# A change to a kernel

A Trainium2 kernel in raw Bass. Each change is traced through the code before it is run; then its result is given, and at the end why.

## The inputs

From the reference program:

~~~python
D_MODEL = 1024
BATCH = 1
SEQ = 256
DEPTH = 1
DEC_BATCH = 8
DEC_SEQ = 8
PAST_LEN = 1024
PAGE_SIZE = 128
HEAD_DIM = 64
A_Q_HEADS = D_MODEL // HEAD_DIM
A_KV_HEADS = A_Q_HEADS // 4
A_GROUP = A_Q_HEADS // A_KV_HEADS
WINDOW = 128
R_HEADS = 8
R_DK = D_MODEL // (2 * R_HEADS)
R_DV = D_MODEL // R_HEADS
R_CHUNK = 128
ROPE_BASE = 10000.0
C_CHUNK = 128
C_GROUPS = 8
C_GROUP_WIDTH = D_MODEL // C_GROUPS
N_EXPERTS = 32
TOP_K = 4
D_FF = D_MODEL
SWIGLU_LIMIT = 7.0
SWIGLU_ALPHA = 1.702
MOE_BLOCK = 128
EPS = 1e-6
IN_SPLITS = (A_Q_HEADS * HEAD_DIM, A_KV_HEADS * HEAD_DIM, A_KV_HEADS * HEAD_DIM,
             R_HEADS * R_DK, R_HEADS * R_DK, R_HEADS * R_DV, R_HEADS * R_DV,
             D_MODEL, D_MODEL, 3 * D_MODEL)
kernel_name = 'hybrid_swa_retention_gmlp_moe_step'
_drawn_inputs = setup_inputs
def setup_inputs(seed: int = 0) -> dict:
    key = jax.random.key(seed)
    ks = iter(jax.random.split(key, 40))
    def nrm(shape, scale):
        return jax.random.normal(next(ks), shape, jnp.float32) * scale
    D = D_MODEL
    w_buf = min(WINDOW, PAST_LEN)
    d_in = sum(IN_SPLITS)
    return {
        'x_prompt': nrm((BATCH, SEQ, D), 1.0),
        'x_sample': nrm((DEC_BATCH, DEC_SEQ, D), 1.0),
        'c_prompt': nrm((BATCH, D), 1.0),
        'c_sample': nrm((DEC_BATCH, D), 1.0),
        'cache_attn_k': nrm((DEPTH, DEC_BATCH, w_buf, A_KV_HEADS, HEAD_DIM), 1.0),
        'cache_attn_v': nrm((DEPTH, DEC_BATCH, w_buf, A_KV_HEADS, HEAD_DIM), 1.0),
        'state_retention': nrm((DEPTH, DEC_BATCH, R_HEADS, R_DK, R_DV), 0.5),
        'ln_mix_g': 1.0 + nrm((DEPTH, D), 0.02),
        'ln_ffn_g': 1.0 + nrm((DEPTH, D), 0.02),
        'w_ada': nrm((DEPTH, D, 6 * D), 0.5 * D ** -0.5),
        'b_ada': nrm((DEPTH, 6 * D), 0.02),
        'w_in': nrm((DEPTH, D, d_in), D ** -0.5),
        'b_gate': nrm((DEPTH, 3 * D), 0.1),
        'q_norm_g': 1.0 + nrm((DEPTH, HEAD_DIM), 0.02),
        'k_norm_g': 1.0 + nrm((DEPTH, HEAD_DIM), 0.02),
        'attn_sinks': nrm((DEPTH, A_Q_HEADS), 0.5),
        'ret_norm_g': 1.0 + nrm((DEPTH, D), 0.02),
        'gm_ln_g': 1.0 + nrm((DEPTH, D), 0.02),
        'gm_ln_b': nrm((DEPTH, D), 0.02),
        'gm_ws': nrm((DEPTH, C_GROUPS, C_CHUNK, C_CHUNK), C_CHUNK ** -0.5),
        'gm_bs': 1.0 + nrm((DEPTH, C_GROUPS, C_CHUNK), 0.02),
        'w_out': nrm((DEPTH, D, D), D ** -0.5),
        'router_w': nrm((DEPTH, D, N_EXPERTS), D ** -0.5),
        'router_b': nrm((DEPTH, N_EXPERTS), 0.01),
        'moe_w1': nrm((DEPTH, N_EXPERTS, D, 2 * D_FF), D ** -0.5),
        'moe_b1': nrm((DEPTH, N_EXPERTS, 2 * D_FF), 0.01),
        'moe_w2': nrm((DEPTH, N_EXPERTS, D_FF, D), D_FF ** -0.5),
        'moe_b2': nrm((DEPTH, N_EXPERTS, D), 0.01),
    }
def setup_inputs(seed=0):
    import zlib
    import numpy as np
    out = dict(_drawn_inputs(seed))
    spreads = {}
    factors = {'cache_attn_k': 2.859,
     'ln_ffn_g': 3.441,
     'b_gate': 4.664,
     'q_norm_g': 21.714,
     'k_norm_g': 8.02,
     'attn_sinks': 200.0,
     'ret_norm_g': 7.629,
     'gm_ln_g': 24.006,
     'gm_ln_b': 24.16,
     'gm_bs': 8.0,
     'router_b': 7.165,
     'moe_b1': 8.0,
     'moe_b2': 64.0}
    for name, (base, spread) in spreads.items():
        noise = np.random.default_rng([zlib.crc32(name.encode()), seed]).standard_normal(out[name].shape)
        drawn = base * np.exp(spread * noise) if base else spread * noise
        out[name] = jnp.asarray(drawn.astype(out[name].dtype))
    for name, factor in factors.items():
        out[name] = (out[name] * factor).astype(out[name].dtype)
    return out
~~~

## The kernel

This version passes the check below. Parts that the changes do not touch are left out, as marked.

~~~python
import numpy as np
import concourse.bass as bass
from concourse import mybir
from concourse.alu_op_type import AluOpType as ALU
ACT = mybir.ActivationFunctionType
AX = mybir.AxisListType
FP32 = mybir.dt.float32
I32 = mybir.dt.int32
U32 = mybir.dt.uint32
BF16 = mybir.dt.bfloat16
P = 128
D = 1024
KD = D // P
HALF = 512
BATCH_S, STEPS = 8, 8
SEQ = 256
TOKENS = SEQ + BATCH_S * STEPS
ROWS = [P, P, TOKENS - 2 * P]
# ... lines 19 to 22 left out
NEXP, TOPK = 32, 4
LIMIT = 7.0
PAST = 1024
EPS = 1e-6
# ... lines 27 to 30 left out
ADA_UNITS, IN_UNITS, OUT_UNITS = 12, 19, 2
# ... lines 32 to 43 left out
MAX_BLOCKS = 64
# ... lines 45 to 63 left out
HALVES = ["s0", "s1", "p0", "p1"]
# ... lines 65 to 93 left out
def build(nc, ctx, ins, outs):
    def sb(name, shape, dt=FP32):
        return ctx.enter_context(nc.sbuf_tensor(name, shape, dt))
    def sem(name):
        return ctx.enter_context(nc.semaphore(name))
    ring = sb("ring", [P, SLOTS, 4096])
    xT = sb("xT", [P, KD, TOKENS])
    R = sb("R", [P, 3, D])
    T = sb("T", [P, 3, D])
    U = sb("U", [P, 3, D])
    V = sb("V", [P, 3, D])
    W = sb("W", [P, 3, D])
# ... lines 106 to 110 left out
    stat = sb("stat", [P, 96])
# ... lines 112 to 115 left out
    ps = ctx.enter_context(nc.psum_tensor("ps", [P, 8, HALF], FP32))
# ... lines 117 to 142 left out
    gains = {"s": (U[0:64, 1, :], 64), "p": (U[:, 0, :], P)}
# ... lines 144 to 179 left out
    gateT = cut(2560, 3 * P)
    y_blk = cut(2944, HALF)
# ... lines 182 to 186 left out
    b1_parts = consts[:, FIRST_CONSTS:FIRST_CONSTS + D].bitcast(BF16)
    b1_whole, b1_rest = V[:, 1, :], U[:, 2, :]
    passed = cut(4736, 2, NEXP)
    hot = cut(3456, 3, TOPK * NEXP)
    hot_gate = cut(3968, 3, TOPK * NEXP)
    top = cut(4480, 3, 8)
    top_at = cut(4512, 3, 8)
    top_gate = cut(4544, 3, TOPK)
# ... lines 195 to 200 stand in the diff
    aux_used = [sem(f"aux_used{i}") for i in range(AUX_BANKS)]
    unit_used, c_in, x_in, consts_in, params_in, mod_bias_in = map(sem, (
        "unit_used", "c_in", "x_in", "consts_in", "params_in", "mod_bias_in"))
    ln_mix_in, gm_in, gate_bias_in, ret_gain_in, ln_ffn_in, x_again_in = map(sem, (
        "ln_mix_in", "gm_in", "gate_bias_in", "ret_gain_in", "ln_ffn_in", "x_again_in"))
    router_in, b2_in, stored, kv_stored, gmlp_stored, retention_stored = map(sem, (
        "router_in", "b2_in", "stored", "kv_stored", "gmlp_stored", "retention_stored"))
    stat_clean, ga_used, gmlp_merged, scaled, merged, silu_done = map(sem, (
        "stat_clean", "ga_used", "gmlp_merged", "scaled", "merged", "silu_done"))
    squared, mean_sq, sqrt_done, select_in, tr_ready, xT_ready = map(sem, (
        "squared", "mean_sq", "sqrt_done", "select_in", "tr_ready", "xT_ready"))
    z_ready, z_used, gates_ready, diag_ready, aux_ready, dve_step = map(sem, (
        "z_ready", "z_used", "gates_ready", "diag_ready", "aux_ready", "dve_step"))
    cv_ready, mixw_ready, gate_biased, gate_ready, roped, state_ready = map(sem, (
        "cv_ready", "mixw_ready", "gate_biased", "gate_ready", "roped", "state_ready"))
    kd_ready, head_centred, head_squared, silu_scaled, new_state, state_stored = map(sem, (
        "kd_ready", "head_centred", "head_squared", "silu_scaled", "new_state", "state_stored"))
    gate2_ready, gate2_taken, y_clean, sum_clean, qk_normed, max_ready = map(sem, (
        "gate2_ready", "gate2_taken", "y_clean", "sum_clean", "qk_normed", "max_ready"))
    exp_done, probs_ready, x1_ready, top_ready, top_exp, routed = map(sem, (
        "exp_done", "probs_ready", "x1_ready", "top_ready", "top_exp", "routed"))
    table_ready, picked, gates_picked, gathered, xg_ready, g_cut_ready = map(sem, (
        "table_ready", "picked", "gates_picked", "gathered", "xg_ready", "g_cut_ready"))
    g_act_ready, act_ready, actT_done, actT_ready, gateT_done, gateT_ready = map(sem, (
        "g_act_ready", "act_ready", "actT_done", "actT_ready", "gateT_done", "gateT_ready"))
    y_ready, added, final_ready, moe_step, scattered, xg_rows = map(sem, (
        "y_ready", "added", "final_ready", "moe_step", "scattered", "xg_rows"))
    turned, b1_in, b1_split, expert_picked = map(sem, (
        "turned", "b1_in", "b1_split", "expert_picked"))
    block = ctx.enter_context(nc.Block())
    def aux_bank(name):
        return ps[:, AUX_FIRST + AUX_AT[name] % AUX_BANKS, :]
    def aux_filled(eng, name):
        eng.wait_ge(aux_ready, AUX_AT[name] + 1)
    def aux_taken(eng, name):
        n = AUX_AT[name]
        eng.wait_ge(aux_used[n % AUX_BANKS], n // AUX_BANKS + 1)
    def used(name):
        return aux_used[AUX_AT[name] % AUX_BANKS]
# ... lines 240 to 244 left out
            eng.wait_ge(aux_ready, AUX_AT[f"ada{n}"] + 1)
        else:
            eng.wait_ge(z_ready, 3 * (n + 1))
    def z_banks(idx):
# ... lines 249 to 257 stand in the diff
            if u >= DENSE_SLOTS:
                unit_consumed(sp, u - DENSE_SLOTS)
            sp.dma_start(ring[:, u % DENSE_SLOTS, :], ins["w_dense"][u, :, :]).then_inc(unit_in[u % DENSE_SLOTS], 16)
        sp.dma_start(silu_c, ins["c"]).then_inc(c_in, 16)
        load_unit(0)
        for j in range(4):
            sp.dma_start(mod_bias[32 * j:32 * j + 32], ins["b_ada"][j].partition_broadcast(32)).then_inc(mod_bias_in, 16)
        load_unit(1)
        sp.dma_start(R[:, 0:2, :], ins["x_prompt"].rearrange("(t p) d -> p t d", p=P)).then_inc(x_in, 16)
        sp.dma_start(R[0:64, 2, :], ins["x_sample"]).then_inc(x_in, 16)
        sp.dma_start(consts[:, 0:FIRST_CONSTS], ins["consts"][:, 0:FIRST_CONSTS]).then_inc(select_in, 16)
        sp.dma_start(ln_gain, ins["ln_mix_g"].partition_broadcast(P)).then_inc(ln_mix_in, 16)
# ... lines 270 to 272 left out
        sp.dma_start(consts[:, FIRST_CONSTS:], ins["consts"][:, FIRST_CONSTS:]).then_inc(consts_in, 16)
        for u in range(5, DENSE_UNITS):
            load_unit(u)
        for j in (0, 3, 4, 5, 1, 2):
            if j < DENSE_SLOTS:
                unit_consumed(sp, DENSE_UNITS - DENSE_SLOTS + j)
            elif j == DENSE_SLOTS:
                sp.wait_ge(merged, 3)
            sp.dma_start(ring[:, j, :], ins["w_moe"][0, j, :, :]).then_inc(unit_in[j], 16)
        sp.wait_ge(table_ready, 1)
        with sp.Fori(1, NEXP) as e:
            before = sp.value_load(table_i[0:1, bass.ds(MAX_BLOCKS + 1 + e, 1)], min_val=1, max_val=MAX_BLOCKS)
# ... lines 285 to 294 stand in the diff
        sp.wait_ge(state_stored, 16 * BATCH_S)
    @block.gpsimd
    def _(pool):
        aux_filled(pool, "ada0")
# ... lines 299 to 306 left out
        pool.dma_start(outs["prompt_k"], V[:, 1, 0:256]).then_inc(kv_stored, 16)
        pool.dma_start(outs["prompt_v"], V[:, 1, 256:512]).then_inc(kv_stored, 16)
        pool.dma_start(outs["sample_k"], V[0:64, 2, 0:256]).then_inc(kv_stored, 16)
        pool.dma_start(outs["sample_v"], V[0:64, 2, 256:512]).then_inc(kv_stored, 16)
        for b in range(2, BATCH_S):
            aux_filled(pool, f"pv2{b - 2}")
            load_cache(b)
        aux_filled(pool, "oback1")
# ... lines 315 to 320 left out
        def add_gate_bias(buf, half, chunk, n):
            pool.wait_ge(gate_bias_in, 16 * n)
            pool.wait_ge(z_used, 4 * (chunk + 1))
            for t, r in enumerate(ROWS):
                v = buf[0:r, t, HALF * half:HALF * half + HALF]
                nc.gpsimd.tensor_tensor(v, v, gate_bias[0:r], ALU.add).then_inc(gate_biased, 1)
# ... lines 327 to 339 left out
        pool.wait_ge(z_used, 4 * (GA1 + 1))
        for t, r in enumerate(ROWS):
            nc.gpsimd.tensor_tensor(XG[0:r, t, :], XG[0:r, t, :], gate_bias_a[0:r], ALU.add).then_inc(gate_biased, 1)
        pool.wait_ge(cv_ready, 3)
        pool.dma_start(outs["sample_gmlp_v"], XC[0:64, 2, :]).then_inc(gmlp_stored, 16)
# ... lines 345 to 350 left out
        for b in range(BATCH_S):
# ... lines 352 to 358 left out
            nc.gpsimd.tensor_scalar(kd[0:64], XQK[0:64, 2, HALF:D], const("of_batch")[0:64, b:b + 1], None, ALU.mult).then_inc(kd_ready, 1)
            if b >= 1:
                pool.wait_ge(new_state, 2 * b)
                pool.dma_start(outs["sample_retention"][b - 1].rearrange("h d e -> d h e"),
                               V[0:64, 2, :].rearrange("p (h e) -> p h e", h=RH)).then_inc(state_stored, 16)
            if b == 2:
                pool.wait_ge(z_used, 4 * (RG1 + 1))
# ... lines 366 to 374 left out
        pool.dma_start(outs["sample_retention"][BATCH_S - 1].rearrange("h d e -> d h e"),
                       V[0:64, 2, :].rearrange("p (h e) -> p h e", h=RH)).then_inc(state_stored, 16)
        pool.dma_start(outs["prompt_retention"].rearrange("h d e -> d h e"), state[0:64]).then_inc(retention_stored, 16)
        pool.dma_start(ln_ffn, ins["ln_ffn_g"].partition_broadcast(P)).then_inc(ln_ffn_in, 16)
        pool.wait_ge(gmlp_merged, 3)
        pool.dma_start(R[:, 0:2, :], ins["x_prompt"].rearrange("(t p) d -> p t d", p=P)).then_inc(x_again_in, 16)
        pool.dma_start(R[0:64, 2, :], ins["x_sample"]).then_inc(x_again_in, 16)
        pool.wait_ge(merged, 3)
        pool.dma_start(router_w, ins["router_w"]).then_inc(router_in, 16)
# ... lines 384 to 388 left out
        for half in range(2):
# ... lines 390 to 392 left out
            parts = b1_parts[:, D * half:D * half + D]
# ... lines 394 to 397 left out
            split(nc.gpsimd.tensor_tensor(b1_rest[64:96], b1_rest[64:96], parts[64:96], ALU.subtract))
            split(nc.gpsimd.tensor_copy(parts[64:96], b1_rest[64:96]))
        pool.wait_ge(retention_stored, 16)
        nc.gpsimd.memset(y_blk, 0.0).then_inc(y_clean, 1)
# ... lines 402 to 408 stand in the diff
        A = nc.scalar.activation
        def sqrt_of(cols, n, r=P):
            act.wait_ge(mean_sq, n)
            A(cols, cols, ACT.Sqrt).then_inc(sqrt_done, 1)
        def take_transposed(n, parts, first=0, last=5):
            for q in range(first, last):
                t, k0, nk = parts[q]
                act.wait_ge(tr_ready, 5 * n + q + 1)
                r = ROWS[t]
                A(xT[:, k0:k0 + nk, t * P:t * P + r], ps[:, TR_BANKS[q], :].rearrange("p (k m) -> p k m", m=r), ACT.Copy).then_inc(xT_ready, 1)
        into = {AQ0: (R, 0, ACT.Copy), AQ1: (R, HALF, ACT.Copy), AKV: (V, 0, ACT.Copy),
                CU0: (W, 0, ACT.Gelu_apprx_tanh), CU1: (W, HALF, ACT.Gelu_apprx_tanh),
                CV0: (XC, 0, ACT.Gelu_apprx_tanh), CV1: (XC, HALF, ACT.Gelu_apprx_tanh),
                RQ: (XQK, 0, ACT.Copy), RK: (XQK, HALF, ACT.Copy), RV0: (XV, 0, ACT.Copy), RV1: (XV, HALF, ACT.Copy),
                GA0: (XG, 0, ACT.Copy), GA1: (XG, HALF, ACT.Copy), GC0: (R, 0, ACT.Copy), GC1: (R, HALF, ACT.Copy),
                RG0: (XG, 0, ACT.Silu), RG1: (XG, HALF, ACT.Silu), GB0: (XC, 0, ACT.Copy), GB1: (XC, HALF, ACT.Copy),
                IN_UNITS: (W, 0, ACT.Copy), IN_UNITS + 1: (W, HALF, ACT.Copy)}
        z_pieces = iter(range(3 * (IN_UNITS + OUT_UNITS)))
        def take_pieces(count):
            for _ in range(count):
# ... lines 429 to 435 left out
                for src, tile, c, w in z_banks(idx):
                    if tile == t:
                        act.wait_ge(z_ready, n + 1)
                        A(buf[0:ROWS[t], t, c0 + c:c0 + c + w], src, func).then_inc(z_used, 1)
        def gate(buf, biased, per_tile):
            for t, r in enumerate(ROWS):
                act.wait_ge(gate_biased, biased + t + 1)
                A(buf[0:r, t, :], buf[0:r, t, :], ACT.Sigmoid).then_inc(gate_ready, 1)
        act.wait_ge(c_in, 16)
        A(silu_c, silu_c, ACT.Silu).then_inc(silu_done, 1)
        act.wait_ge(x_in, 32)
        act.wait_ge(stat_clean, 1)
        for t in (2, 0, 1):
            A(W[0:ROWS[t], t, :], R[0:ROWS[t], t, :], ACT.Square, accum_out=stat[0:ROWS[t], t:t + 1]).then_inc(squared, 1)
# ... lines 450 to 457 left out
        def take_kT(t):
            name = f"kT{t}"
            aux_filled(act, name)
            A(kTa[0:64, :, t * P:t * P + ROWS[t]], aux_bank(name)[0:64, 0:4 * ROWS[t]].rearrange("p (h m) -> p h m", h=4), ACT.Copy).then_inc(used(name), 1)
        def take_qT(t):
            n = 2 if t == 2 else 4
            for q in range(n):
# ... lines 465 to 473 left out
                A(dst, src, ACT.Copy, scale=param("q_gain")[0:64]).then_inc(used(name), 1)
        softmaxes = [0]
        def softmax(count, width):
# ... lines 477 to 480 left out
            A(stat[:, 56:56 + count], stat[:, 60:60 + count], ACT.Exp).then_inc(exp_done, 1)
        for t in range(3):
            take_kT(t)
        for t in range(2):
            take_qT(t)
            for g in range(KVH):
                softmax(4, P * (t + 1))
                take_pieces(2)
                for k in range(t + 1):
                    name = f"pT{t}{g}{k}"
                    aux_filled(act, name)
                    A(pT[:, k, :], aux_bank(name), ACT.Copy).then_inc(used(name), 1)
        take_qT(2)
        for b in range(BATCH_S):
# ... lines 495 to 499 left out
            A(pT[:, 0, 0:P], aux_bank(name)[:, 0:P], ACT.Copy).then_inc(used(name), 1)
            name = f"pv2{b}"
            aux_filled(act, name)
            A(oT[0:64, :, b * STEPS:(b + 1) * STEPS], aux_bank(name)[0:64, 0:P].rearrange("p (h t) -> p h t", h=QH), ACT.Copy).then_inc(used(name), 1)
        for h in range(2):
            name = f"oback{h}"
            aux_filled(act, name)
            A(T[0:64, 2, HALF * h:HALF * h + HALF], aux_bank(name)[0:64], ACT.Copy).then_inc(used(name), 1)
# ... lines 508 to 510 left out
        for t in range(2):
            for h in range(2):
                for src, dst in (("rqT", rqT), ("rkT", rkT)):
                    name = f"{src}{t}{h}"
                    aux_filled(act, name)
                    A(dst[0:64, 4 * h:4 * h + 4, :], aux_bank(name)[0:64].rearrange("p (h m) -> p h m", h=4), ACT.Copy).then_inc(used(name), 1)
                take_pieces(2)
                name = f"ro{t}{h}"
                aux_filled(act, name)
                A(U[:, t, HALF * h:HALF * h + HALF], aux_bank(name), ACT.Copy).then_inc(used(name), 1)
        for name, dst in (("rqT2", rqT), ("rkT2", rkT)):
            aux_filled(act, name)
            A(dst[0:64, :, 0:64], aux_bank(name)[0:64].rearrange("p (h m) -> p h m", h=8), ACT.Copy).then_inc(used(name), 1)
        take_pieces(2)
        aux_filled(act, "ro2")
        A(ro_s, aux_bank("ro2"), ACT.Copy).then_inc(used("ro2"), 1)
        gate(R, 6, 1)
        def square_heads(t):
            act.wait_ge(head_centred, t + 1)
            if t:
                act.wait_ge(mean_sq, 8 + t)
            A(squares[0:ROWS[t]], U[0:ROWS[t], t, :], ACT.Square).then_inc(head_squared, 1)
            sqrt_of(stat[:, 16:24], 9 + t)
        for b in range(BATCH_S):
            take_pieces(SAMPLE_PIECES[b])
            if b in (1, 3):
                square_heads(b // 2)
        gate(XC, 12, 1)
        for h in range(2):
            name = f"rback{h}"
# ... lines 541 to 547 stand in the diff
                name = f"g1{s}{h}"
# ... lines 549 to 561 stand in the diff
            act.wait_ge(gate2_ready, bank + 1)
            A(V[0:rows, t, HALF * (bank % 2):HALF * (bank % 2) + HALF], ps[0:rows, bank, :], ACT.Copy).then_inc(gate2_taken, 1)
        def take_gathered(i):
            act.wait_ge(gathered, i)
            A(xg_s, ps[:, 3, :], ACT.Copy).then_inc(xg_rows, 1)
        def take_turned(i):
            act.wait_ge(turned, i)
            A(xgT, ps[:, 3, :].rearrange("p (c a s) -> p c a s", c=4, a=2), ACT.Copy).then_inc(xg_ready, 1)
        take_gathered(1)
        take_turned(1)
        aux_filled(act, "gT")
        A(gateT[:, 0:TOKENS], aux_bank("gT")[:, 0:TOKENS], ACT.Copy).then_inc(used("gT"), 1)
# ... lines 574 to 577 left out
        n_blocks = act.value_load(table_i[0:1, MAX_BLOCKS:MAX_BLOCKS + 1], min_val=NEXP, max_val=MAX_BLOCKS - 1)
        with act.Fori(1, n_blocks + 1) as i:
            act.wait_ge(g_cut_ready, i)
            A(g_act, g_cut, ACT.Gelu_apprx_sigmoid).then_inc(g_act_ready, 1)
            take_gathered(i + 1)
            act.wait_ge(actT_done, i)
            A(actT, ps[:, 4, :].rearrange("p (c a s) -> p c a s", c=4, a=2), ACT.Copy).then_inc(actT_ready, 1)
            act.wait_ge(gateT_done, i)
            act.wait_ge(scattered, 3 * i)
            A(gateT[:, 0:TOKENS], ps[:, 5, 0:TOKENS], ACT.Copy).then_inc(gateT_ready, 1)
            take_turned(i + 1)
            act.wait_ge(unit_used, EXPERT_UNITS * i + 5)
            A(y_blk, ps[:, 2, :], ACT.Copy).then_inc(y_ready, 1)
    @block.vector
    def _(dve):
        X = nc.vector
        counts = {}
        def done(ins, signal=dve_step):
            counts[signal.name] = counts.get(signal.name, 0) + 1
            ins.then_inc(signal, 1)
            dve.wait_ge(signal, counts[signal.name])
        def rows(v, r, *shape):
            return v[0:r].to_broadcast([r, *shape])
        done(X.memset(stat[:, :], 1.0), stat_clean)
        def add_ada_bias(n):
# ... lines 603 to 612 stand in the diff
                    name = f"gain{n}{s}{h}"
                    cols = slice(HALF * h, HALF * h + HALF)
                    aux_filled(dve, name)
                    X.scalar_tensor_tensor(out=out[:, cols], in0=aux_bank(name)[0:r], scalar=1.0, in1=gain[0:r, cols],
# ... lines 617 to 630 stand in the diff
                    r = ROWS[t]
                    ins = X.tensor_tensor(T[0:r, t, cols], W[0:r, t, cols], aux_bank(name)[0:r], ALU.add)
                    if t == tiles[-1]:
                        ins.then_inc(used(name), 1)
                    else:
                        done(ins)
        dve.wait_ge(mod_bias_in, 64)
# ... lines 638 to 650 stand in the diff
        def head_rms(x, cols, scale, eps, n):
            r, heads, _ = x.shape
            sq = T[0:r, 1, 0:heads * HD].rearrange("p (h e) -> p h e", h=heads)
            done(X.tensor_tensor(sq, x, x, ALU.mult))
            done(X.tensor_reduce(cols[0:r], sq, AX.X, ALU.add))
            done(X.tensor_scalar(cols[0:r], cols[0:r], scale, eps, ALU.mult, ALU.add), mean_sq)
            dve.wait_ge(sqrt_done, n)
            done(X.reciprocal(cols[0:r], cols[0:r]))
            done(X.tensor_tensor(x, x, cols[0:r].unsqueeze(2).to_broadcast([r, heads, HD]), ALU.mult))
        for t, r in enumerate(ROWS):
            dve.wait_ge(z_used, 4 * AQ1 + (1, 2, 4)[t])
            head_rms(R[0:r, t, :].rearrange("p (h e) -> p h e", h=QH), stat[:, 24:40], 1.0, HD * EPS, 2 + t)
        for t, r in enumerate(ROWS):
            dve.wait_ge(z_used, 4 * AKV + (1, 2, 4)[t])
            head_rms(V[0:r, t, 0:256].rearrange("p (h e) -> p h e", h=KVH), stat[:, 40:44], 1.0 / HD, EPS, 5 + t)
            done(X.tensor_tensor(V[0:r, t, 0:256], V[0:r, t, 0:256], param("k_gain")[0:r], ALU.mult), qk_normed)
# ... lines 667 to 669 left out
        def softmax(count, width, sink, ada=None):
            softmaxes[0] += 1
            done(X.tensor_reduce(stat[:, 60:60 + count], probs[:, 0:count, 0:width], AX.X, ALU.max))
            done(X.tensor_tensor(stat[:, 60:60 + count], stat[:, 60:60 + count], sink, ALU.max))
            done(X.tensor_scalar(stat[:, 48:48 + count], stat[:, 60:60 + count], -1.0, None, ALU.mult))
# ... lines 675 to 683 left out
        for t in range(2):
            for g in range(KVH):
                if t == 0:
                    name = f"sc0{g}0"
                    aux_filled(dve, name)
                    X.tensor_tensor(probs[:, :, 0:P], aux_bank(name).rearrange("p (h k) -> p h k", h=4),
                                    window[:, P:2 * P].unsqueeze(1).to_broadcast([P, 4, P]), ALU.add).then_inc(used(name), 1)
                    aux_taken(dve, name)
                else:
                    for k in range(2):
                        name = f"sc1{g}{k}"
                        aux_filled(dve, name)
                        X.tensor_tensor(probs[:, 2 * k:2 * k + 2, :], aux_bank(name).rearrange("p (h k) -> p h k", h=2),
                                        window.unsqueeze(1).to_broadcast([P, 2, 2 * P]), ALU.add).then_inc(used(name), 1)
# ... lines 698 to 701 left out
                X.tensor_copy(T[:, t, 256 * g:256 * g + 256], aux_bank(name)[:, 0:256]).then_inc(used(name), 1)
                aux_taken(dve, name)
        for b in range(BATCH_S):
# ... lines 705 to 707 left out
            X.tensor_tensor(probs[:, 0, P:192], aux_bank(name)[:, P:192], new_mask[:, b, :], ALU.add).then_inc(used(name), 1)
            aux_taken(dve, name)
            softmax(1, 192, param("sink_rows"))
        def mix(t):
            r = ROWS[t]
            bias = param("mix_bias_s" if t == 2 else "mix_bias")
            for h in range(2):
# ... lines 715 to 717 left out
                X.tensor_tensor(tmp.rearrange("p (g c) -> p g c", g=4), aux_bank(name)[0:r].rearrange("p (g c) -> p g c", g=4),
                                bias[0:r, 4 * h:4 * h + 4].unsqueeze(2).to_broadcast([r, 4, 128]), ALU.add).then_inc(used(name), 1)
# ... lines 720 to 739 left out
        dve.wait_ge(z_used, 4 * (CV1 + 1))
# ... lines 741 to 748 left out
        dve.wait_ge(z_used, 4 * (RK + 1))
# ... lines 750 to 765 left out
        for t in range(2):
            for h in range(2):
                name = f"ra{t}{h}"
                aux_filled(dve, name)
                X.tensor_tensor(ra[:, h, :].rearrange("p (h m) -> p h m", h=4), aux_bank(name).rearrange("p (h m) -> p h m", h=4), causal4, ALU.mult).then_inc(used(name), 1)
            for h in range(2):
# ... lines 772 to 776 left out
                if t == 0:
                    X.tensor_tensor(st, src, dec, ALU.mult).then_inc(used(name), 1)
                else:
                    X.tensor_tensor(st, src, st, ALU.add).then_inc(used(name), 1)
# ... lines 781 to 783 left out
        X.tensor_tensor(ra[0:64, 0, :].rearrange("p (h m) -> p h m", h=8), aux_bank("ra2")[0:64].rearrange("p (h m) -> p h m", h=8),
                        const("blockcausal")[0:64].unsqueeze(1).to_broadcast([64, 8, 64]), ALU.mult).then_inc(used("ra2"), 1)
# ... lines 786 to 807 left out
        for b in range(BATCH_S):
# ... lines 809 to 813 left out
            X.tensor_tensor(mine, aux_bank(name)[:, 0:64].rearrange("p (h t) -> p h t", h=RH), mine, ALU.add).then_inc(used(name), 1)
            for h in range(2):
# ... lines 816 to 819 left out
                X.tensor_tensor(new, aux_bank(name)[0:64], st, ALU.add).then_inc(used(name), 1)
# ... lines 821 to 831 left out
        def merge_retention(t):
            r = ROWS[t]
            dve.wait_ge(gate_ready, 6 + t + 1)
            done(X.tensor_tensor(U[0:r, t, :], U[0:r, t, :], XC[0:r, t, :], ALU.mult))
            done(X.tensor_tensor(T[0:r, t, :], T[0:r, t, :], U[0:r, t, :], ALU.add), merged)
# ... lines 837 to 841 left out
        silu_times(2)
        merge_retention(2)
        dve.wait_ge(x_again_in, 32)
        for name in ("g1p0", "g1p1", "g1s0", "g1s1"):
# ... lines 846 to 863 stand in the diff
        def pick_slots():
            X.tensor_tensor(pick, iota.unsqueeze(1).to_broadcast([P, 3, BLOCK]), sel_now[:, 0, :].unsqueeze(2).to_broadcast([P, 3, BLOCK]), ALU.is_equal).then_inc(picked, 1)
        logits = rtmp
        done(X.memset(logits, 0.0))
        done(X.memset(slot_of, -1.0))
        done(X.memset(pick_gate, 0.0))
        done(X.memset(gateT, 0.0), added)
        for t, r in enumerate(ROWS):
            name = f"lg{t}"
            aux_filled(dve, name)
            X.tensor_tensor(logits[0:r, t, :], aux_bank(name)[0:r, 0:NEXP], param("router_b")[0:r], ALU.add).then_inc(used(name), 1)
        for t in range(3):
            aux_taken(dve, f"lg{t}")
# ... lines 877 to 886 left out
        done(X.tensor_reduce(select_e, hot.rearrange("p t (k e) -> p t e k", k=TOPK), AX.X, ALU.add), routed)
        aux_filled(dve, "cnt")
        counted = rtmp[:, 1, :]
        X.tensor_copy(counted, aux_bank("cnt")[:, 0:NEXP]).then_inc(used("cnt"), 1)
# ... lines 891 to 894 left out
        done(X.tensor_tensor_scan(out=cum_of, data0=ones[:, 0:NEXP], data1=n_of, initial=0.0, op0=ALU.mult, op1=ALU.add))
# ... lines 896 to 902 left out
        for t, r in enumerate(ROWS):
# ... lines 904 to 906 left out
            X.scalar_tensor_tensor(out=s, in0=aux_bank(name)[0:r, 0:NEXP], scalar=1.0, in1=select_e[0:r, t, :], op0=ALU.add, op1=ALU.mult).then_inc(used(name), 1)
# ... lines 908 to 914 left out
        X.tensor_copy(table_i[0:1, 0:MAX_BLOCKS], table[0:1, 0, :]).then_inc(used("table"), 1)
# ... lines 916 to 935 left out
        n_blocks = dve.value_load(table_i[0:1, MAX_BLOCKS:MAX_BLOCKS + 1], min_val=NEXP, max_val=MAX_BLOCKS - 1)
        with dve.Fori(1, n_blocks + 1) as i:
# ... lines 938 to 946 left out
            X.tensor_scalar(g_cut, ps[:, 0, :], LIMIT, None, ALU.min).then_inc(g_cut_ready, 1)
            dve.wait_ge(unit_used, EXPERT_UNITS * i + 3)
            X.tensor_scalar(u_cut, ps[:, 1, :], LIMIT, -LIMIT, ALU.min, ALU.max).then_inc(dve_step, 1)
            pick_expert(e_next)
            dve.wait_ge(dve_step, i + counts["dve_step"])
            dve.wait_ge(g_act_ready, i)
            X.scalar_tensor_tensor(out=h_act, in0=u_cut, scalar=1.0, in1=g_act, op0=ALU.add, op1=ALU.mult).then_inc(act_ready, 1)
            for t, r in enumerate(ROWS):
# ... lines 955 to 967 stand in the diff
        mm = nc.tensor.matmul
        def tr(out, in_, r, **kw):
            return nc.tensor.transpose(out, in_, ident[0:r, 0:r], **kw)
        def aux_free(name):
# ... lines 972 to 974 left out
        def modulation(n):
# ... lines 976 to 979 left out
            for k in range(KD):
                for j in range(4):
                    last = mm(aux_bank(name)[32 * j:32 * j + 32, 0:128], silu_c[:, k, :], wv[:, k, 128 * j:128 * j + 128],
                              start=(k == 0), stop=(k == KD - 1), skip_group_check=True)
            last.then_inc(aux_ready, 1)
        def spread(n, bank, cols, r):
            for j in range(4):
                last = mm(bank[0:r, 128 * j:128 * j + 128], select[:, j, cols:cols + r], mod[:, n, :], start=True, stop=True)
            return last
        def spread_halves(kind, first, halves):
            for x in halves:
                name = f"{kind}{x}"
# ... lines 992 to 1002 stand in the diff
                ready(t, k0)
                r = ROWS[t]
                for k in range(nk):
                    tr_last = tr(ps[:, TR_BANKS[q], k * r:k * r + r], buf[0:r, t, (k0 + k) * P:(k0 + k + 1) * P], r)
                tr_last.then_inc(tr_ready, 1)
        z_pieces = iter(range(3 * (IN_UNITS + OUT_UNITS)))
        def project(count):
            for _ in range(count):
# ... lines 1011 to 1014 left out
                if t == 0:
                    unit_arrived(pe, u)
                    if idx >= 2:
                        pe.wait_ge(z_used, 4 * (idx - 1))
                if t < 2:
                    for k in range(KD):
                        last = mm(banks[t][0], xT[:, k, t * P:t * P + P], wv[:, k, :], start=(k == 0), stop=(k == KD - 1))
                else:
                    if idx >= 1:
                        pe.wait_ge(z_used, 4 * idx)
                    for k in range(KD):
                        for a in range(2):
                            last = mm(banks[2 + a][0], xT[:, k, 2 * P:TOKENS], wv[:, k, 256 * a:256 * a + 256],
                                      start=(k == 0), stop=(k == KD - 1), skip_group_check=True)
                last.then_inc(z_ready, 1)
        pe.wait_ge(silu_done, 1)
        for kind, chunks in (("gain0", (2, 3)), ("shift0", (0, 1))):
            for n in chunks:
                modulation(n)
            pe.wait_ge(select_in, 16)
# ... lines 1035 to 1041 stand in the diff
        modulation(5)
        pe.wait_ge(consts_in, 16)
        for t, r in enumerate(ROWS):
            pe.wait_ge(qk_normed, t + 1)
            name = f"kT{t}"
            aux_free(name)
            for g in range(KVH):
                last = tr(aux_bank(name)[0:64, g * r:g * r + r], V[0:r, t, g * HD:(g + 1) * HD], r)
            last.then_inc(aux_ready, 1)
        def transpose_queries(t):
            n, r = (2, 64) if t == 2 else (4, P)
            for q in range(n):
                name = f"qT{t}{q}"
                aux_free(name)
                for m in range(QH // n):
                    h = q * (QH // n) + m
                    last = tr(aux_bank(name)[0:64, m * r:m * r + r], R[0:r, t, h * HD:(h + 1) * HD], r)
# ... lines 1059 to 1197 left out
        for b in range(BATCH_S):
# ... lines 1199 to 1201 left out
            for n in range(RH):
                last = mm(aux_bank(name)[:, n * STEPS:(n + 1) * STEPS], V[0:64, b % 2, n * RDV:(n + 1) * RDV],
# ... lines 1204 to 1206 left out
            for h in range(2):
                name = f"rs2{b}{h}"
                aux_free(name)
                for n in range(4):
                    hh = 4 * h + n
                    last = mm(aux_bank(name)[0:64, n * P:n * P + P], kd[0:64, hh * RDK:(hh + 1) * RDK],
# ... lines 1213 to 1216 left out
        for h in range(2):
            name = f"rback{h}"
            aux_free(name)
            for n in range(4):
# ... lines 1221 to 1246 stand in the diff
        aux_free("cnt")
        for s, r in enumerate(ROWS):
            last = mm(aux_bank("cnt")[:, 0:NEXP], ones[0:r, :], select_e[0:r, s, :], start=(s == 0), stop=(s == 2))
        last.then_inc(aux_ready, 1)
        for t, r in enumerate(ROWS):
            name = f"pos{t}"
            aux_free(name)
            for s in range(t + 1):
                w = const("before") if s == t else ones
                last = mm(aux_bank(name)[0:r, 0:NEXP], w[0:ROWS[s], 0:r], select_e[0:ROWS[s], s, :], start=(s == 0), stop=(s == t))
# ... lines 1257 to 1259 left out
        mm(aux_bank("table")[:, 0:2 * MAX_BLOCKS], ones[0:MAX_BLOCKS, :], table_rows[0:MAX_BLOCKS].rearrange("p a g -> p (a g)"),
           start=True, stop=True).then_inc(aux_ready, 1)
        def gather(n):
            pe.wait_ge(picked, n)
            for t, r in enumerate(ROWS):
                for a in range(2):
                    last = mm(ps[64 * a:64 * a + 64, 3, :], pick[0:r, t, :], T[0:r, t, HALF * a:HALF * a + HALF],
                              start=(t == 0), stop=(t == 2), skip_group_check=True)
            last.then_inc(gathered, 1)
        def turn(n):
            pe.wait_ge(xg_rows, n)
# ... lines 1271 to 1281 stand in the diff
        gather(1)
        turn(1)
        pe.wait_ge(gates_ready, 1)
        aux_free("gT")
        for t, r in enumerate(ROWS):
# ... lines 1287 to 1292 left out
        n_blocks = pe.value_load(table_i[0:1, MAX_BLOCKS:MAX_BLOCKS + 1], min_val=NEXP, max_val=MAX_BLOCKS - 1)
        with pe.Fori(1, n_blocks + 1) as i:
# ... lines 1295 to 1297 left out
            for half in range(2):
                for j in (2 * half, 2 * half + 1):
                    pe.wait_ge(unit_in[j], 16 * e + 16 * (filled(j) + 1))
                    wv = ring[:, j, :].rearrange("p (k c) -> p k c", k=4)
                    for k in range(4):
                        for a in range(2):
                            last = mm(ps[64 * a:64 * a + 64, half, :], xgT[:, k, j % 2, :], wv[:, k, HALF * a:HALF * a + HALF],
# ... lines 1305 to 1313 left out
            scatter(i, 0)
            gather(i + 1)
            pe.wait_ge(act_ready, i)
            for c in range(4):
                last = tr(ps[:, 4, c * P:(c + 1) * P], h_act[:, c * P:(c + 1) * P], P)
            last.then_inc(actT_done, 1)
            pe.wait_ge(gates_picked, i)
            for t, r in enumerate(ROWS):
                last = tr(ps[:, 5, t * P:t * P + r], pick_gate[0:r, t, :, :], r)
            last.then_inc(gateT_done, 1)
            scatter(i, 1)
            pe.wait_ge(actT_ready, i)
            for j in (4, 5):
                pe.wait_ge(unit_in[j], 16 * e + 16 * (filled(j) + 1))
                wv = ring[:, j, :].rearrange("p (k c) -> p k c", k=4)
                for k in range(4):
                    for a in range(2):
                        last = mm(ps[64 * a:64 * a + 64, 2, :], actT[:, k, j - 4, :], wv[:, k, HALF * a:HALF * a + HALF],
                                  start=(j == 4 and k == 0), stop=(j == 5 and k == 3), skip_group_check=True)
                last.then_inc(unit_used, 1)
                if j == 4:
                    turn(i + 1)
# ... lines 1336 to 1343 stand in the diff
    c["ident"][:] = np.eye(P)
    c["causal"][:] = p[:, None] <= p[None, :]
    q = np.arange(64)
    c["blockcausal"][:64] = (q[:, None] // STEPS == q[None, :] // STEPS) & (q[:, None] <= q[None, :])
# ... lines 1348 to 1415 left out
OUT_SHAPES = {
# ... lines 1417 to 1420 left out
def kernel(**inputs):
# ... lines 1422 to 1426 left out
    outs = {name: nc.dram_tensor("out_" + name, shape, FP32, kind="ExternalOutput").ap() for name, shape in OUT_SHAPES.items()}
# ... lines 1428 to 1436 left out
~~~

## The check

Each version is built for the chip and then run in the instruction-level simulator with its race detector on. The run must end, and the outputs must be finite and agree with the reference within bounds. A version can fail by a data race, a semaphore race, a deadlock, NaN or inf, wrong values, a read of memory that it has not written, or a refusal by the build. The simulator fills memory that was never written with NaN and refuses most reads of bytes that still belong to an earlier tile. The race detector takes semaphore waits and drains, with what follows from them, as order. Queue order serves between TensorE's matmuls and transposes, except in the row-tile case below; on another engine it does not order a compute instruction's write after an earlier compute instruction's read, whatever the distance. It also counts as data races, when nothing orders them, two engines on one PSUM bank and 32-partition quadrant, reads included; two matmuls from different row tiles of one tiling mode into one bank and quadrant; and two Pool instructions in which different Q7 cores both read or both write the same 16 partitions, the cores being counted from each operand's start partition. A wait on an engine's compute instruction covers its earlier compute instructions. Most reads of SBUF or PSUM bytes last written under another tensor's name are refused, padding included.

## Change 1, to the kernel above

~~~diff
--- before.py
+++ after.py
@@ -195,6 +195,7 @@
     top_sum = cut(4560, 3)
     table_rows = cut(4608, 2, MAX_BLOCKS)
     xg_s = W[:, 2, 0:HALF]
+    h_ready, summed = sem("h_ready"), sem("summed")
     unit_in = [sem(f"unit_in{s}") for s in range(SLOTS)]
     state_in = [sem(f"state_in{i}") for i in range(2)]
     cache_in = [sem(f"cache_in{i}") for i in range(2)]
@@ -249,9 +250,10 @@
         s = idx % 2
         return [(ps[:, s, :], 0, 0, HALF), (ps[:, 2 + s, :], 1, 0, HALF),
                 (ps[0:64, 4, 0:256], 2, 0, 256), (ps[64:128, 4, 0:256], 2, 256, 256)]
+    FINAL_BANKS = [6, 0, 2]
     TR_BANKS = [4, 0, 1, 3, 2]
     TR_NORM = [(2, 0, 8), (0, 0, 4), (1, 0, 4), (0, 4, 4), (1, 4, 4)]
-    TR_MERGED = [(0, 0, 4), (0, 4, 4), (1, 0, 4), (1, 4, 4), (2, 0, 8)]
+    TR_LATER = [(0, 0, 4), (0, 4, 4), (1, 0, 4), (1, 4, 4), (2, 0, 8)]
     @block.sync
     def _(sp):
         def load_unit(u):
@@ -285,10 +287,12 @@
             for j in range(EXPERT_UNITS):
                 sp.wait_ge(unit_used, EXPERT_UNITS * before + j)
                 sp.dma_start(ring[:, j, :], ins["w_moe"][bass.ds(e, 1), j, :, :].rearrange("a p n -> p (a n)")).then_inc(unit_in[j], 16)
+        for t in range(2):
+            sp.wait_ge(final_ready, t + 1)
+            sp.dma_start(outs["y_prompt"][t * P:(t + 1) * P, :], R[:, t, :]).then_inc(stored, 16)
         sp.wait_ge(final_ready, 3)
-        sp.dma_start(outs["y_prompt"].rearrange("(t p) d -> p t d", p=P), R[:, 0:2, :]).then_inc(stored, 16)
         sp.dma_start(outs["y_sample"], R[0:64, 2, :]).then_inc(stored, 16)
-        sp.wait_ge(stored, 32)
+        sp.wait_ge(stored, 48)
         sp.wait_ge(kv_stored, 64)
         sp.wait_ge(gmlp_stored, 16)
         sp.wait_ge(retention_stored, 16)
@@ -402,7 +406,7 @@
         pool.wait_ge(y_clean, 1)
         for a in range(2):
             pool.dma_start(y_blk[64 * a:64 * a + NEXP], ins["b2"][:, HALF * a:HALF * a + HALF]).then_inc(b2_in, 16)
-        aux_taken(pool, "shift1p1")
+        pool.wait_ge(h_ready, 3)
         nc.gpsimd.memset(U[:, :, :], 0.0).then_inc(sum_clean, 1)
     @block.scalar
     def _(act):
@@ -541,7 +545,7 @@
             aux_filled(act, name)
             A(U[0:64, 2, HALF * h:HALF * h + HALF], aux_bank(name)[0:64], ACT.Copy).then_inc(used(name), 1)
         square_heads(2)
-        take_transposed(1, TR_MERGED, 0, 4)
+        take_transposed(1, TR_LATER, 0, 4)
         act.wait_ge(state_stored, 16 * BATCH_S)
         for s, rows, t in (("p", P, 0), ("s", 64, 2)):
             for h in range(2):
@@ -549,13 +553,22 @@
                 aux_filled(act, name)
                 A(V[0:rows, t, HALF * h:HALF * h + HALF], aux_bank(name)[0:rows], ACT.Copy).then_inc(used(name), 1)
         take_pieces(2)
-        take_transposed(1, TR_MERGED, 4)
-        for t, pieces in enumerate((3, 1, 0)):
+        take_transposed(1, TR_LATER, 4)
+        for x in HALVES:
+            name = f"shift1{x}"
+            aux_filled(act, name)
+            cols = slice(HALF * int(x[1]), HALF * int(x[1]) + HALF)
+            if x[0] == "s":
+                A(T[0:64, 2, cols], aux_bank(name)[0:64], ACT.Copy).then_inc(used(name), 1)
+            else:
+                A(T[:, 0, cols], aux_bank(name), ACT.Copy)
+                A(T[:, 1, cols], aux_bank(name), ACT.Copy).then_inc(used(name), 1)
+        for t, pieces in enumerate((2, 1, 1)):
             take_pieces(pieces)
             act.wait_ge(x1_ready, t + 1)
             A(W[0:ROWS[t], t, :], R[0:ROWS[t], t, :], ACT.Square, accum_out=stat[0:ROWS[t], t:t + 1]).then_inc(squared, 1)
-        sqrt_of(stat[:, 0:3], 12)
-        take_transposed(2, TR_NORM)
+            sqrt_of(stat[:, t:t + 1], 12 + t)
+        take_transposed(2, TR_LATER)
         act.wait_ge(top_ready, 1)
         A(top_gate, top_gate, ACT.Exp).then_inc(top_exp, 1)
         for bank, (rows, t) in enumerate(((P, 0), (P, 0), (64, 2), (64, 2))):
@@ -603,10 +616,11 @@
             name = f"ada{n}"
             aux_filled(dve, name)
             X.tensor_tensor(mod[:, n, :], aux_bank(name)[:, 0:128], mod_bias[:, n // 4, 128 * (n % 4):128 * (n % 4) + 128], ALU.add).then_inc(used(name), 1)
-        def root_mean_square(n):
-            done(X.tensor_scalar(stat[:, 0:3], stat[:, 0:3], 1.0 / D, EPS, ALU.mult, ALU.add), mean_sq)
+        def root_mean_square(tiles, n):
+            mean, root = stat[:, tiles], stat[:, 4 + tiles.start:4 + tiles.stop]
+            done(X.tensor_scalar(mean, mean, 1.0 / D, EPS, ALU.mult, ALU.add), mean_sq)
             dve.wait_ge(sqrt_done, n)
-            done(X.reciprocal(stat[:, 4:7], stat[:, 0:3]))
+            done(X.reciprocal(root, mean))
         def scale_gain(gain, n):
             for s, (out, r) in gains.items():
                 for h in range(2):
@@ -617,14 +631,13 @@
                                            op0=ALU.add, op1=ALU.mult).then_inc(used(name), 1)
             for x in HALVES:
                 aux_taken(dve, f"gain{n}{x}")
-        def normalise():
-            for t in (2, 0, 1):
-                r = ROWS[t]
-                done(X.scalar_tensor_tensor(out=W[0:r, t, :], in0=R[0:r, t, :], scalar=stat[0:r, 4 + t:5 + t],
-                                            in1=gains["s" if t == 2 else "p"][0][0:r], op0=ALU.mult, op1=ALU.mult))
-        def shift(n):
+        def normalise(t):
+            r = ROWS[t]
+            done(X.scalar_tensor_tensor(out=W[0:r, t, :], in0=R[0:r, t, :], scalar=stat[0:r, 4 + t:5 + t],
+                                        in1=gains["s" if t == 2 else "p"][0][0:r], op0=ALU.mult, op1=ALU.mult))
+        def shift():
             for x, tiles in (("s0", (2,)), ("s1", (2,)), ("p0", (0, 1)), ("p1", (0, 1))):
-                name = f"shift{n}{x}"
+                name = f"shift0{x}"
                 cols = slice(HALF * int(x[1]), HALF * int(x[1]) + HALF)
                 aux_filled(dve, name)
                 for t in tiles:
@@ -638,13 +651,14 @@
         add_ada_bias(2)
         add_ada_bias(3)
         dve.wait_ge(squared, 3)
-        root_mean_square(1)
+        root_mean_square(slice(0, 3), 1)
         dve.wait_ge(ln_mix_in, 16)
         scale_gain(ln_gain, 0)
-        normalise()
+        for t in (2, 0, 1):
+            normalise(t)
         add_ada_bias(0)
         add_ada_bias(1)
-        shift(0)
+        shift()
         for x in HALVES:
             aux_taken(dve, f"shift0{x}")
         dve.wait_ge(params_in, 16)
@@ -846,18 +860,22 @@
             aux_taken(dve, name)
         dve.wait_ge(ln_ffn_in, 16)
         scale_gain(ln_ffn, 1)
-        for h in range(2):
-            cols = slice(HALF * h, HALF * h + HALF)
-            for t, r in enumerate(ROWS):
-                dve.wait_ge(z_used, 4 * (IN_UNITS + h) + (1, 2, 4)[t])
-                done(X.tensor_tensor(W[0:r, t, cols], W[0:r, t, cols], V[0:r, 2 if t == 2 else 0, cols], ALU.mult))
-                done(X.tensor_tensor(R[0:r, t, cols], R[0:r, t, cols], W[0:r, t, cols], ALU.add), x1_ready if h else dve_step)
-        dve.wait_ge(squared, 6)
-        root_mean_square(12)
-        normalise()
-        shift(1)
         for x in HALVES:
             aux_taken(dve, f"shift1{x}")
+        def residual(t, h):
+            r = ROWS[t]
+            cols = slice(HALF * h, HALF * h + HALF)
+            dve.wait_ge(z_used, 4 * (IN_UNITS + h) + (1, 2, 4)[t])
+            done(X.tensor_tensor(W[0:r, t, cols], W[0:r, t, cols], V[0:r, 2 if t == 2 else 0, cols], ALU.mult))
+            done(X.tensor_tensor(R[0:r, t, cols], R[0:r, t, cols], W[0:r, t, cols], ALU.add), x1_ready if h else dve_step)
+        for t in range(3):
+            residual(t, 0)
+        for t, r in enumerate(ROWS):
+            residual(t, 1)
+            dve.wait_ge(squared, 3 + t + 1)
+            root_mean_square(slice(t, t + 1), 12 + t)
+            normalise(t)
+            done(X.tensor_tensor(T[0:r, t, :], W[0:r, t, :], T[0:r, t, :], ALU.add), h_ready)
         dve.wait_ge(retention_stored, 16)
         dve.wait_ge(params_in, 16)
         iota = const("iota")
@@ -955,13 +973,18 @@
                 dve.wait_ge(scattered, 3 * i + t - 2)
                 both = U[0:r, t, :].rearrange("p (a b) -> p a b", a=2)
                 X.tensor_tensor(both, ps[0:r, 6:8, :], both, ALU.add).then_inc(added, 1)
+        dve.wait_ge(added, 3 * n_blocks + 1)
+        for t, r in enumerate(ROWS):
+            X.tensor_tensor(U[0:r, t, :], U[0:r, t, :], V[0:r, 2 if t == 2 else 0, :], ALU.mult).then_inc(scaled, 1)
+            dve.wait_ge(scaled, t + 1)
+            X.tensor_tensor(R[0:r, t, :], R[0:r, t, :], U[0:r, t, :], ALU.add).then_inc(summed, 1)
+            dve.wait_ge(summed, t + 1)
         for t, r in enumerate(ROWS):
             dve.wait_ge(scattered, 3 * n_blocks + t + 1)
-            both = U[0:r, t, :].rearrange("p (a b) -> p a b", a=2)
-            X.tensor_tensor(both, ps[0:r, 6:8, :], both, ALU.add).then_inc(added, 1)
-            dve.wait_ge(added, 3 * n_blocks + t + 2)
-            X.tensor_tensor(U[0:r, t, :], U[0:r, t, :], V[0:r, 2 if t == 2 else 0, :], ALU.mult).then_inc(scaled, 1)
-            dve.wait_ge(scaled, t + 1)
+            first = FINAL_BANKS[t]
+            X.tensor_tensor(U[0:r, t, :].rearrange("p (a b) -> p a b", a=2), ps[0:r, first:first + 2, :],
+                            V[0:r, 2 if t == 2 else 0, :].rearrange("p (a b) -> p a b", a=2), ALU.mult).then_inc(scaled, 1)
+            dve.wait_ge(scaled, 3 + t + 1)
             X.tensor_tensor(R[0:r, t, :], R[0:r, t, :], U[0:r, t, :], ALU.add).then_inc(final_ready, 1)
     @block.tensor
     def _(pe):
@@ -992,11 +1015,9 @@
                 aux_free(name)
                 cols, r = (P, 64) if x[0] == "s" else (0, P)
                 spread(first + int(x[1]), aux_bank(name), cols, r).then_inc(aux_ready, 1)
-        def shifted(n):
-            def ready(t, k0):
-                for x in (("s0", "s1") if t == 2 else (f"p{k0 // 4}",)):
-                    aux_taken(pe, f"shift{n}{x}")
-            return ready
+        def shifted(t, k0):
+            for x in (("s0", "s1") if t == 2 else (f"p{k0 // 4}",)):
+                aux_taken(pe, f"shift0{x}")
         def transpose_all(buf, parts, ready, n, first=0, last=5):
             for q in range(first, last):
                 t, k0, nk = parts[q]
@@ -1035,7 +1056,7 @@
             for n in chunks:
                 aux_taken(pe, f"ada{n}")
             spread_halves(kind, chunks[0], HALVES)
-        transpose_all(T, TR_NORM, shifted(0), 0)
+        transpose_all(T, TR_NORM, shifted, 0)
         pe.wait_ge(xT_ready, 5)
         project(9)
         modulation(4)
@@ -1221,26 +1242,34 @@
                 hh = 4 * h + n
                 last = tr(aux_bank(name)[0:64, n * P:n * P + P], ro_s[:, hh * 64:hh * 64 + 64], P)
             last.then_inc(aux_ready, 1)
-        merged_tile = lambda t, k0: pe.wait_ge(merged, t + 1)
-        transpose_all(T, TR_MERGED, merged_tile, 1, 0, 4)
+        def is_merged(t, k0):
+            pe.wait_ge(merged, t + 1)
+        transpose_all(T, TR_LATER, is_merged, 1, 0, 4)
         spread_halves("g1", 4, ("p0", "p1", "s0", "s1"))
         pe.wait_ge(xT_ready, 9)
         project(2)
-        transpose_all(T, TR_MERGED, merged_tile, 1, 4)
+        transpose_all(T, TR_LATER, is_merged, 1, 4)
         spread_halves("gain1", 8, HALVES)
-        spread_halves("shift1", 6, HALVES[0:3])
+        spread_halves("shift1", 6, HALVES)
         pe.wait_ge(xT_ready, 10)
         project(4)
-        spread_halves("shift1", 6, HALVES[3:])
-        transpose_all(T, TR_NORM, shifted(1), 2)
-        pe.wait_ge(xT_ready, 15)
-        pe.wait_ge(router_in, 16)
-        for t, r in enumerate(ROWS):
-            name = f"lg{t}"
+        pe.wait_ge(z_used, 4 * (IN_UNITS + 2))
+        def is_normed(t, k0):
+            pe.wait_ge(h_ready, t + 1)
+        def router_logits(t):
+            r, name = ROWS[t], f"lg{t}"
             aux_free(name)
             for k in range(KD):
                 last = mm(aux_bank(name)[0:r, 0:NEXP], xT[:, k, t * P:t * P + r], router_w[:, k, :], start=(k == 0), stop=(k == KD - 1))
             last.then_inc(aux_ready, 1)
+        transpose_all(T, TR_LATER, is_normed, 2, 0, 4)
+        pe.wait_ge(router_in, 16)
+        for t in range(2):
+            pe.wait_ge(xT_ready, 10 + 2 * (t + 1))
+            router_logits(t)
+        transpose_all(T, TR_LATER, is_normed, 2, 4)
+        pe.wait_ge(xT_ready, 15)
+        router_logits(2)
         for bank, (cols, r) in enumerate(((0, P), (0, P), (P, 64), (P, 64))):
             spread(10 + bank % 2, ps[:, bank, :], cols, r).then_inc(gate2_ready, 1)
         pe.wait_ge(routed, 1)
@@ -1271,11 +1300,13 @@
             for c in range(4):
                 last = tr(ps[:, 3, c * P:(c + 1) * P], xg_s[:, c * P:(c + 1) * P], P)
             last.then_inc(turned, 1)
+        def scatter_tile(t, first):
+            for a in range(2):
+                last = mm(ps[:, first + a, :], gateT[64 * a:64 * a + 64, t * P:(t + 1) * P], y_blk[64 * a:64 * a + 64, :], start=True, stop=True)
+            last.then_inc(scattered, 1)
         def scatter(n, t):
             pe.wait_ge(added, 3 * n + t - 2)
-            for a in range(2):
-                last = mm(ps[:, 6 + a, :], gateT[64 * a:64 * a + 64, t * P:(t + 1) * P], y_blk[64 * a:64 * a + 64, :], start=True, stop=True)
-            last.then_inc(scattered, 1)
+            scatter_tile(t, 6)
         def filled(j):
             return DENSE_UNITS // DENSE_SLOTS if j < DENSE_SLOTS else 0
         pe.wait_ge(gate2_taken, 4)
@@ -1336,8 +1367,9 @@
                     scatter(i, 2)
         pe.wait_ge(y_ready, n_blocks + 1)
         pe.wait_ge(gateT_ready, n_blocks + 1)
+        pe.wait_ge(added, 3 * n_blocks + 1)
         for t in range(3):
-            scatter(n_blocks + 1, t)
+            scatter_tile(t, FINAL_BANKS[t])
 def shape_constants():
     c = {name: np.zeros((P, width), np.float32) for name, width in CONST_WIDTHS}
     p = np.arange(P)
~~~

### Trace

**Step 1. The hunks, in order.**
- Semaphores `h_ready` and `summed` are new.
- `FINAL_BANKS = [6, 0, 2]` is new, and `TR_MERGED` becomes `TR_LATER` with the same content.
- sync: `y_prompt` goes out as two DMAs after `final_ready` 1 and 2; `stored` is awaited at 48.
- Pool: the memset of `U` waits for `h_ready` 3 instead of `shift1p1`.
- - ScalarE: six `shift1` copies into `T`; pieces (2, 1, 1); a sqrt per tile (12, 13, 14); the third transposes taken in `TR_LATER` order.
- VectorE: `root_mean_square(tiles, n)`, `normalise(t)`, `shift()` for norm 0 only, `residual(t, h)`, and a per-tile second norm ending in `T = W + T`.
- VectorE tail: `U*V` and `R+U` first, then PSUM times `V` from banks 6/7, 0/1, 2/3.
- TensorE: four `shift1` spreads before `project(4)`, a wait for `z_used` 84, router logits per tile, `scatter_tile`, and a wait on `added`.

**Step 2. Aux order and the fourth `shift1` spread.** `aux_filled` waits for `AUX_AT[name] + 1`, so the production order must be kept. Before: gain1 ×4, shift1 s0 s1 p0, `project(4)`, shift1 p1, lg0.. After: gain1 ×4, shift1 s0 s1 p0 p1, `project(4)`, lg0.. Projections fill z banks, so the name order is the same.

Can p1 block TensorE before `project(4)`? `aux_free` needs some earlier occupant taken, possibly `shift1s0`. ScalarE takes it after `take_pieces(2)` and `take_transposed(1, TR_LATER, 4)`. Their producers, `project(2)` and the fifth transpose, stand earlier on TensorE. The gain1 banks are taken by VectorE in `scale_gain(ln_ffn, 1)`, ahead of its new `aux_taken` waits. No cycle arises. Each name still gives one increment; for p halves it sits on the second copy, which covers the first.

**Step 3. ScalarE writes to `T`.** Are merged values still being read? The copy waits for `aux_ready` of `shift1s0`, issued on TensorE after all five merged transposes; that increment covers the earlier transposes. Those waited for `merged` 3, so VectorE's last writes are ordered too. VectorE later reads `T` only after `aux_taken(dve, f"shift1{x}")` for all four. The values are s into tile 2 rows 0:64 and p into tiles 0 and 1, the old addends. Every byte read later is written.

**Step 4. Pieces and residual, with numbers.** ScalarE has taken pieces (19,0) and (19,1). The t=0 trip takes two: (19,2), bringing `z_used` to 80, and (20,0), to 81. VectorE's `residual(t, 0)` waits are 77, 78, 80. `residual(0, 1)` waits for 4·20+1 = 81, met. `x1_ready` becomes 1 and ScalarE squares tile 0. The t=1 trip takes (20,1) to 82, which `residual(1, 1)` needs. The t=2 trip takes (20,2) to 84, as `residual(2, 1)` needs. TensorE's bank-4 wait for (20,2) is 80, reached in the first trip. The total is four, as before.

Could the Square output in `W[:, t]` hit something live? It comes after `x1_ready` t+1, when both halves of tile t have been added; later pieces write other tiles of `W`.

**Step 5. Statistics.** `squared` reached 3 at the start; the new waits are 4, 5, 6, one per Square. `mean_sq` and `sqrt_done`: `square_heads` used 9, 10, 11, so 12, 13, 14 follow. Tile 0: Square, `squared` 4; VectorE scales `stat[:, 0:1]`, `mean_sq` 12; ScalarE Sqrt, `sqrt_done` 12; reciprocal into `stat[:, 4:5]`. ScalarE's Square for tile 1 touches column 1 while VectorE reads column 0 or 4, so bytes are disjoint. Column 2, rows 64 to 127, starts from `memset(stat, 1.0)` and is only scaled and rooted, so it stays finite. The first call, `slice(0, 3)`, yields `stat[:, 4:7]`, as before.

**Step 6. `normalise(t)` and `T`.** `W[t]` is overwritten after `squared` 4+t, behind ScalarE's write. `done` waits between the `W` write and its read; by the Trainium skill's VectorE page the DRAIN after every op does not make a same-engine read after write safe. Gains in `U[:, 0]` and `U[0:64, 1]` were awaited in `scale_gain`. Pool clears `U` after `h_ready` 3, which follows the last `normalise`. Nothing ahead of `h_ready` 3 needs a later Pool instruction. That hunk closes.

**Step 7. The third transposes.** They write banks 4, 0, 1, 3, 2, which are z banks. `pe.wait_ge(z_used, 4 * (IN_UNITS + 2))` = 84 means ScalarE has read all. Is 84 reachable while TensorE sits there? Step 4's chain uses only ScalarE and VectorE after `project(4)`: yes. `xT` is rewritten only after `tr_ready` 11, issued behind the projections that read it.

Logits: lg0 reads `xT` tile 0 after `xT_ready` 12 (two pieces), lg1 after 14, lg2 after 15. The parts order gives tile 0 the pieces 11 and 12, tile 1 the pieces 13 and 14, tile 2 the piece 15. `take_transposed(2, TR_LATER)` runs in that same order. gate2 spreads into banks 0 to 3 follow `xT_ready` 15, and their copies into `V` come after `h_ready` 3, hence after the residual reads of `V`.

**Step 8. Final scatter banks.** After the loop TensorE writes 6/7, 0/1, 2/3. Old `scatter(n_blocks + 1, 0)` waited for 3n+3−2 = 3n+1, the same as the new wait; `added` holds 1 from the `gateT` memset plus 3 per trip. With n = 32 that is 97.

Are banks 0 to 3 free? Bank 0: VectorE `g_cut`, then `g_cut_ready`, awaited by ScalarE before its last `y_ready`. Bank 1: `u_cut`, awaited before `act_ready`, awaited by TensorE. Bank 2: ScalarE's `y_blk` copy, whose increment is `y_ready` itself. Bank 3: `take_gathered(n+1)` and `take_turned(n+1)` precede that copy on ScalarE. `y_ready` at n_blocks + 1 closes all; it is the old wait.

Row tiles: a=0 uses rows 0:64 into banks 6, 0, 2; a=1 uses rows 64:128 into 7, 1, 3. No two share a bank; earlier users of these banks were evacuated first.

**Step 9. VectorE tail.** `added` ≥ 3n+1 covers the last sum. `scaled` runs 1 to 3, then 4 to 6; `summed` separates the read of `U` from its overwrite. The PSUM product has one PSUM operand and one SBUF operand, which the Trainium skill's PSUM page allows; it reads two banks after `scattered` 3n+t+1 while TensorE writes another pair. The result R + U·V + s·V equals R + (U+s)·V. `final_ready` t+1 releases tile t's DMA while later tiles of `R` change: separate bytes. Three DMAs give 48.

**Step 10. Unseen lines.** `AUX_AT`, `aux_free` and the first `sqrt_of` call are left out; nothing printed contradicts them.

**Step 11. Weighing.** No fault was found. The riskiest new access is the final scatter into banks 0 to 3, closed by `pe.wait_ge(y_ready, n_blocks + 1)`; next is ScalarE's write of `T`, closed by `aux_filled(act, name)` behind the merged transposes. The forecast is a pass.

Verdict before the run: it passes the check (chance of passing: 87 in 100).

### Result

The version passed the check.

## Why change 1 passed

A near version deadlocked:

~~~text
DeadlockException: Deadlock detected!
simulate(): machine quiescent with 23 timeline(s) still parked — deadlock:
  The program has branches, so an instruction said to be still to come may never run.
  Core 0: PE is stuck at I-4544 (Matmult, kernel.py:1306): added (Sem188) is 103 and must be >= 104. Everything found on this core that adds to it has run; DVE I-2068 (TensorTensor, kernel.py:975) is the last in program order.
  Core 0: SP is stuck at I-209 (DMACopy, kernel.py:292): final_ready (Sem189) is 1 and must be >= 2. DVE I-2099 (TensorTensor, kernel.py:988) would add 1, but comes 1 instruction after I-2097, where DVE is stuck; 1 more instruction would add to it.
[cut]
~~~

From that version to this one:

~~~diff
--- before.py
+++ after.py
@@ -1301,9 +1301,11 @@
                 last = tr(ps[:, 3, c * P:(c + 1) * P], xg_s[:, c * P:(c + 1) * P], P)
             last.then_inc(turned, 1)
-        def scatter(n, t, first=6):
-            pe.wait_ge(added, 3 * n + t - 2)
+        def scatter_tile(t, first):
             for a in range(2):
                 last = mm(ps[:, first + a, :], gateT[64 * a:64 * a + 64, t * P:(t + 1) * P], y_blk[64 * a:64 * a + 64, :], start=True, stop=True)
             last.then_inc(scattered, 1)
+        def scatter(n, t):
+            pe.wait_ge(added, 3 * n + t - 2)
+            scatter_tile(t, 6)
         def filled(j):
             return DENSE_UNITS // DENSE_SLOTS if j < DENSE_SLOTS else 0
@@ -1366,6 +1368,7 @@
         pe.wait_ge(y_ready, n_blocks + 1)
         pe.wait_ge(gateT_ready, n_blocks + 1)
+        pe.wait_ge(added, 3 * n_blocks + 1)
         for t in range(3):
-            scatter(n_blocks + 1, t, FINAL_BANKS[t])
+            scatter_tile(t, FINAL_BANKS[t])
 def shape_constants():
     c = {name: np.zeros((P, width), np.float32) for name, width in CONST_WIDTHS}
~~~

The riskiest place is the order of the final scatters against `added`. Before this change, VectorE's tail summed each last scatter into `U` and raised `added` per tile. The new tail raises `scaled`, `summed` and `final_ready` instead, so `added` ends at 1 + 3·n_blocks: one from `done(X.memset(gateT, 0.0), added)` and three per trip.

`pe.wait_ge(added, 3 * n_blocks + 1)` asks for exactly that total, once, and `scatter_tile(t, FINAL_BANKS[t])` waits for nothing more. Tiles 1 and 2 need no further wait on `added`, because they go to banks 0/1 and 2/3, which `pe.wait_ge(y_ready, n_blocks + 1)` frees.

The near version called `scatter(n_blocks + 1, t, FINAL_BANKS[t])`, whose wait is 3·n_blocks + 1 + t. Its run stopped with `added` at 103, which is 3·34 + 1. Tile 0 passed at 103; tile 1 needed 104, and everything that adds to the semaphore had run. SP's `final_ready` of 1 against 2 agrees: only tile 0 was finished. The rule comes from the code's counts and the message: a wait above the sum of all increments never ends.

On a chip. No chip run of this version is shown, and a pass in the simulator leaves that open.

The trace in hindsight. The forecast was right. Step 8 decided it: `added` holds 1 plus three per trip, and the new wait asks for 3·n_blocks + 1. It recounts correctly; the trace's 97 is its example for 32 blocks, while the near run's 103 fits 34. Step 8 did not set out that the old per-tile waits for tiles 1 and 2, 3·n_blocks + 2 and + 3, would now be unreachable. Step 8's use of `y_ready` at n_blocks + 1 rests on an increment before the loop that is not printed, and step 10 names the left-out `AUX_AT`, `aux_free` and first `sqrt_of` call; the pass settles these for the simulator only.

To carry over. When a change takes increments of a semaphore out of a tail, recount the semaphore's final total and compare every later wait on it, including waits hidden in a shared helper whose threshold grows with the tile index.
